# A change to a kernel

A Trainium2 kernel in raw Bass. Each change is traced through the code before it is run; then its result is given, and at the end why.

## The inputs

From the reference program:

~~~python
D_MODEL = 1024
BATCH = 1
SEQ = 512
DEPTH = 2
HEAD_DIM = 64
EPS = 1e-6
N_BRANCH = 3
CONV_WIDTH = D_MODEL
CONV_KERNEL = 31
RET_HEADS = 4
RET_QK_DIM = D_MODEL // RET_HEADS
RET_V_DIM = 2 * RET_QK_DIM
RET_CHUNK = 128
RET_THETA = 10000.0
ATTN_HEADS = D_MODEL // HEAD_DIM
ATTN_KV_HEADS = 4
ATTN_WINDOW = 128
ATTN_BLOCK = 128
ROPE_THETA = 500000.0
ROPE_DIM = HEAD_DIM // 4
IN_SPLITS = (
    2 * CONV_WIDTH,
    CONV_WIDTH,
    RET_HEADS * RET_QK_DIM,
    RET_HEADS * RET_QK_DIM,
    RET_HEADS * RET_V_DIM,
    RET_HEADS * RET_V_DIM,
    ATTN_HEADS * HEAD_DIM,
    ATTN_KV_HEADS * HEAD_DIM,
    ATTN_KV_HEADS * HEAD_DIM,
    ATTN_HEADS * HEAD_DIM,
    N_BRANCH * D_MODEL,
)
IN_WIDTH = sum(IN_SPLITS)
DEPTH_2 = 1
CHUNK = 64
GM_BLOCK = 128
GM_GROUP_DIM = 128
GM_WIDTH = D_MODEL
GM_GROUPS = GM_WIDTH // GM_GROUP_DIM
HG_DK = 128
HG_DV = 128
HG_HEADS = D_MODEL // 128
HG_KWIDTH = HG_HEADS * HG_DK
HG_WIDTH = HG_HEADS * HG_DV
HG_CHUNK = 16
def setup_inputs(seed=0):
    out = dict(first_inputs(seed))
    for name, value in second_inputs(seed + 1).items():
        if name != "x":
            out[name + "_2"] = value
    return out
def setup_inputs(seed=0):
    import zlib
    import numpy as np
    out = dict(_drawn_inputs(seed))
    spreads = {}
    factors = {'conv_b': 3.066,
     'conv_ln_g': 5.144,
     'conv_ln_b': 5.909,
     'q_norm_g': 8.0,
     'k_norm_g': 8.0,
     'attn_sink': 8.0}
    for name, (base, spread) in spreads.items():
        noise = np.random.default_rng([zlib.crc32(name.encode()), seed]).standard_normal(out[name].shape)
        drawn = base * np.exp(spread * noise) if base else spread * noise
        out[name] = __import__('jax').numpy.asarray(drawn.astype(out[name].dtype))
    for name, factor in factors.items():
        out[name] = (out[name] * factor).astype(out[name].dtype)
    return out
~~~

## The kernel

This version passes the check below. Parts that the changes do not touch are left out, as marked.

~~~python
import concourse.bass as bass
from concourse import mybir
from contextlib import ExitStack
P = 128
T = 512
PRIMED = 1
D = 1024
NT = D // P
DEPTH = 2
TAPS = 31
PAD = TAPS // 2
PARTNER = [r + 8 if r < 8 else r - 8 if r < 16 else r for r in range(32)]
# ... lines 13 to 17 left out
VW = T + 2 * PAD
# ... lines 19 to 22 left out
FF_GROUPS = (8, 8, 6)
ALPHA = 2.0 ** 0.25
RMS_EPS = 1e-6
LN_EPS = 1e-5
LAYER_GROUPS = 39
LAYER_USES = 49
GLU, QKV0, RET, RET3, ATT, ATT_OUT, CONV_GATE, CONV_OUT, RET_GATE, W_OUT = (
    (0, 0), (4, 4), (6, 6), (18, 21), (22, 26), (25, 35), (29, 39), (31, 41), (35, 45), (37, 47))
BLOCK_G = DEPTH * LAYER_GROUPS
BLOCK_U = DEPTH * LAYER_USES
HG, GM_V, HG_OUT, GM_U, GM_OUT, MIX_OUT, PLE = (0, 8, 10, 14, 16, 20, 22)
# ... lines 34 to 45 left out
U_A, U_B, U_C, U_VT, U_SG, U_T, U_VF, U_DT = 0, 2048, 4096, 6144, 8192, 10240, 12288, 13312
def build(nc, ins, out, xsave):
    f32, f32r, i16, i32 = mybir.dt.float32, mybir.dt.float32r, mybir.dt.int16, mybir.dt.int32
    A = mybir.ActivationFunctionType
    O = mybir.AluOpType
    AX = mybir.AxisListType.X
    ctx = ExitStack()
    with ctx:
        def sb(name, shape, dt=f32):
            return ctx.enter_context(nc.sbuf_tensor(name, shape, dt))
        raw = sb("raw", [P, 2, NT * P])
        whi = sb("whi", [P, 4, NT * P], f32r)
        wlo = sb("wlo", [P, 4, NT * P], f32r)
        hhi = sb("hhi", [P, NT, T], f32r)
        hlo = sb("hlo", [P, NT, T], f32r)
        zhi = sb("zhi", [P, NT, T], f32r)
        zlo = sb("zlo", [P, NT, T], f32r)
        cv = sb("cv", [P, NT, VW])
        yr = sb("yr", [P, NT, T])
# ... lines 65 to 77 left out
        gem = ctx.enter_context(nc.psum_tensor("gem", [P, 4, T], f32))
        xp = ctx.enter_context(nc.psum_tensor("xp", [P, 4, T], f32))
        H = ((hhi, hlo), (zhi, zlo), (zhi, zlo))
        Z = ((zhi, zlo), (hhi, hlo), (hhi, hlo))
# ... lines 82 to 86 left out
        def scores_of(t, hf):
            return gem[:, hf, :] if t % 2 == 0 else (gem[:, 2, :] if hf == 0 else xp[:, 2, :])
        def spans(c):
            return [(n, slice(i * 2 * P, i * 2 * P + width(n))) for i, n in enumerate(BLOCK_SETS[c])]
# ... lines 91 to 108 left out
        MG, XN = tiles(U_A, 8), tiles(U_C, 8)
# ... lines 110 to 122 left out
        VG = XC = tiles(0, 8)
# ... lines 124 to 135 left out
        EPS64 = rsq[:, 64:65]
        LB, OML, NBF, LBT = lbs[:, 0:8], lbs[:, 8:16], lbs[:, 16:24], lbs[:, 24:40]
        def sem(name):
            return ctx.enter_context(nc.semaphore(name))
        raw_in = [sem(f"raw_in{i}") for i in range(2)]
        hi_done, lo_done, slab_done = sem("hi_done"), sem("lo_done"), sem("slab_done")
        evac = [sem(f"evac{b}") for b in range(4)]
        const_in, x_in, x_out, tab_in, vec_in = (sem(n) for n in ("const_in", "x_in", "x_out", "tab_in", "vec_in"))
        x_first = [sem(f"x_first{i}") for i in range(4)]
        gm_in, gb_in, p_in, out_done = (sem(n) for n in ("gm_in", "gb_in", "p_in", "out_done"))
        consts, passed = sem("consts"), sem("passed")
# ... lines 147 to 153 stand in the diff
        layer_done, out_ready = sem("layer_done"), sem("out_ready")
        lg_ready, dt_arg, dt_ready, roped = sem("lg_ready"), sem("dt_arg"), sem("dt_ready"), sem("roped")
        v_done, v_sums, v_ready, score_done, st_ready = (sem(n) for n in (
            "v_done", "v_sums", "v_ready", "score_done", "st_ready"))
        vt_done, vt_ready = sem("vt_done"), sem("vt_ready")
        pv_done, o_ready, conv_done = sem("pv_done"), sem("o_ready"), sem("conv_done")
        osq, ossq, ovar, orstd = (sem(n) for n in ("osq", "ossq", "ovar", "orstd"))
        a_sq, a_ssq, a_rs, a_kn, a_rope = (sem(n) for n in ("a_sq", "a_ssq", "a_rs", "a_kn", "a_rope"))
        s_done, m_ready, p_exp, r_ready, p_ready0, p_ready1 = (sem(n) for n in (
            "s_done", "m_ready", "p_exp", "r_ready", "p_ready0", "p_ready1"))
        t_done, t_ready, ao_done, ao_read, th_ready = (sem(n) for n in (
            "t_done", "t_ready", "ao_done", "ao_read", "th_ready"))
        csum, cmean, cssq, cvar, crstd, cn, cs = (sem(n) for n in (
            "csum", "cmean", "cssq", "cvar", "crstd", "cn", "cs"))
        lb_arg, lb_exp, lb_ready = (sem(n) for n in ("lb_arg", "lb_exp", "lb_ready"))
        f_ready, lf_ready, scan_done, gap_ready, eb_ready, gap_exp, ke_ready, qd_ready = (sem(n) for n in (
            "f_ready", "lf_ready", "scan_done", "gap_ready", "eb_ready", "gap_exp", "ke_ready", "qd_ready"))
        klev_ready, lev_ready = sem("klev_ready"), sem("lev_ready")
        hg_t, hg_tr, hg_sc, hg_sel, hg_p, hg_up, hg_inter = (sem(n) for n in (
            "hg_t", "hg_tr", "hg_sc", "hg_sel", "hg_p", "hg_up", "hg_inter"))
        hg_osq, hg_var, hg_rstd = sem("hg_osq"), sem("hg_var"), sem("hg_rstd")
        ones_ready = sem("ones_ready")
        merged_in, merged_hi = sem("merged_in"), sem("merged_hi")
        vn_ready, vn_t, vnt_ready, gm_done, gm_read = (sem(n) for n in (
            "vn_ready", "vn_t", "vnt_ready", "gm_done", "gm_read"))
        sg_used = sem("sg_used")
# ... lines 180 to 183 left out
        def _(sp):
            W = ins["slabs"]
            sp.dma_start(raw[:, 0, :], W[0]).then_inc(raw_in[0], 16)
            for i in range(4):
                sp.dma_start(XN[:, 2 * i:2 * i + 2, :], ins["x"][:, 2 * i:2 * i + 2, :]).then_inc(x_first[i], 16)
            sp.dma_start(raw[:, 1, :], W[1]).then_inc(raw_in[1], 16)
            with sp.Fori(1, N_SLABS // 2) as g:
                for s in range(2):
                    sp.wait_ge(lo_done, g * 2 + (s - 1))
                    sp.dma_start(raw[:, s, :], W[g * 2 + s]).then_inc(raw_in[s], 16)
            for n, i in enumerate(LAST_ORDER):
                sp.wait_ge(out_ready, n + 1)
                sp.dma_start(out[i], yr[:, i, :]).then_inc(out_done, 16)
# ... lines 197 to 199 left out
        def _(pool):
# ... lines 201 to 205 left out
            pool.memset(cv[:, :, 0:PAD], 0.0).then_inc(consts, 1)
            pool.memset(cv[:, :, PAD + T:VW], 0.0).then_inc(consts, 1)
            def low(G, k):
                pool.wait_ge(hi_done, G * 4 + (k + 1))
                for h in range(2):
                    c = slice(h * NT * P // 2, (h + 1) * NT * P // 2)
                    part = pool.tensor_tensor(wlo[:, k % 4, c], raw[:, k % 2, c], whi[:, k % 4, c].bitcast(f32),
                                              O.subtract)
                part.then_inc(lo_done, 1)
# ... lines 215 to 231 left out
            for L in range(DEPTH):
# ... lines 233 to 237 left out
                for h in range(2):
                    pool.memset(yr[:, 4 * h:4 * h + 4, :], 0.0).then_inc(yr_clear, 1)
# ... lines 240 to 249 left out
            pool.wait_ge(ds_ready, 1)
            for i in LAST_ORDER[3:]:
                pool.tensor_tensor(cv[:, i, 0:T], cv[:, i, 0:T], DS, O.add).then_inc(far_ready, 1)
        @block.tensor
        def _(pe):
            pe.sem_inc(slab_done, 1)
            pe.wait_ge(consts, 1)
            pe.wait_ge(ones_ready, 1)
            (hhi, hlo), (zhi, zlo) = H[DEPTH], Z[DEPTH]
            def gemm(G, k, outs, first=None):
                pe.wait_ge(lo_done, G * 4 + (k + 1))
                for bank, uses, terms in outs:
                    pe.wait_ge(evac[bank], uses + PRIMED)
                    for n, (r, hi, lo) in enumerate(terms):
                        if first is not None:
                            pe.wait_ge(first[0], first[1] + (n + 1))
                        wh = whi[:, k % 4, r * P:(r + 1) * P]
                        wl = wlo[:, k % 4, r * P:(r + 1) * P]
                        o = gem[:, bank, :]
                        pe.matmul(o, wh, hi, start=(n == 0), stop=False)
# ... lines 270 to 275 stand in the diff
                    gemm(G, k, [(k % 4, uses + (k - k0) // 4, [(r, hi[:, r, :], lo[:, r, :]) for r in range(n)])], first)
                def hslab(G, k, uses, first=None, k0=0):
                    full(G, k, uses, hhi, hlo, first=first, k0=k0)
                def zslab(G, k, uses, first=None, n=NT, k0=0):
                    full(G, k, uses, zhi, zlo, n, first, k0)
                def abreast(G, ks, uses, first, k0=0):
                    for r in range(NT):
                        pe.wait_ge(h_ready, first + (r + 1))
                        for k in ks:
                            if r == 0:
                                pe.wait_ge(lo_done, G * 4 + (k + 1))
                                pe.wait_ge(evac[k % 4], uses + (k - k0) // 4 + PRIMED)
                            wh, wl = (w[:, k % 4, r * P:(r + 1) * P] for w in (whi, wlo))
                            o = gem[:, k % 4, :]
                            pe.matmul(o, wh, hhi[:, r, :], start=(r == 0), stop=False)
                            pe.matmul(o, wh, hlo[:, r, :], start=False, stop=False)
                            mm = pe.matmul(o, wl, hhi[:, r, :], start=False, stop=(r == NT - 1))
                            if r == NT - 1:
                                mm.then_inc(slab_done, 1)
                def half(G, k, uses, first=None):
                    gemm(G, k, [((2 * k + j) % 4, uses + (2 * k + j) // 4,
                                 [(4 * j + r, zhi[:, r, :], zlo[:, r, :]) for r in range(4)]) for j in range(2)], first)
                return hslab, zslab, abreast, half
            def square_sum(n, bank):
                pe.wait_ge(sq_sum, n + 1)
                pe.matmul(xp[:, bank, :], ones[:, :], TT[:, 2, :], start=True, stop=False)
                pe.wait_ge(sq_ready, 8 * n + 8)
                pe.matmul(xp[:, bank, :], ones[:, :], TT[:, 1, :], start=False, stop=True).then_inc(ssq, 1)
# ... lines 304 to 315 left out
            def layer(L):
                g0, u0 = L * LAYER_GROUPS, L * LAYER_USES
                (hhi, hlo), (zhi, zlo) = H[L], Z[L]
                hslab, zslab, abreast, half = forms(L)
                def plain_rows(i, a, b, arriving=False):
                    k = i % 4
                    for r in range(a, b):
                        if arriving:
                            pe.wait_ge(h_ready, L * 16 + (r + 1))
                        if r == 0:
                            pe.wait_ge(lo_done, (g0 + GLU[0]) * 4 + (i + 1))
                            pe.wait_ge(evac[k], u0 + GLU[1] + i // 4 + PRIMED)
                        wh, wl = (w[:, k, r * P:(r + 1) * P] for w in (whi, wlo))
                        pe.matmul(gem[:, k, :], wh, zhi[:, r, :], start=(r == 0), stop=False)
                        pe.matmul(gem[:, k, :], wh, zlo[:, r, :], start=False, stop=False)
                        mm = pe.matmul(gem[:, k, :], wl, zhi[:, r, :], start=False, stop=(r == NT - 1))
                        if r == NT - 1:
                            mm.then_inc(slab_done, 1)
# ... lines 334 to 350 left out
                for k in range(4):
                    hslab(g0 + GLU[0] + n0, k, u0 + GLU[1] + n0, (h_ready, L * 16 + 8) if k == 0 else None)
                with pe.Fori(n0 + 1, 4) as it:
                    for k in range(4):
                        hslab(g0 + (it + GLU[0]), k, u0 + (it + GLU[1]))
                def values(G, u):
                    for s in range(4):
                        pe.wait_ge(lo_done, G * 4 + (4 + s + 1))
                        for tb in range(4):
                            if s == 0:
                                pe.wait_ge(evac[tb], u + 1 + PRIMED)
                            o, c = gem[:, tb, :], slice(tb * P, (tb + 1) * P)
                            for kt in range(2):
                                wh, wl = (w[:, s, kt * T:(kt + 1) * T] for w in (whi, wlo))
                                k = 2 * s + kt
                                pe.matmul(o, hhi[:, k, c], wh, start=(k == 0), stop=False)
                                pe.matmul(o, hhi[:, k, c], wl, start=False, stop=False)
                                mm = pe.matmul(o, hlo[:, k, c], wh, start=False, stop=(k == NT - 1))
                            if s == 3 and tb < 3:
                                mm.then_inc(v_done, 1)
                        mm.then_inc(slab_done, 1)
# ... lines 372 to 457 left out
                def rows(k, a, b):
                    bank, use = (k, u) if k < 4 else (3, u + (k - 3))
                    for r in range(a, b):
                        if r == 0:
                            pe.wait_ge(lo_done, G * 4 + (k + 1))
                            pe.wait_ge(evac[bank], use + PRIMED)
                        wh, wl = (w[:, k % 4, r * P:(r + 1) * P] for w in (whi, wlo))
# ... lines 465 to 468 left out
                        if r == NT - 1:
                            mm.then_inc(slab_done, 1)
                def qk(t):
# ... lines 472 to 482 left out
                    for n, cols in spans(c):
                        lo, hi = max(n - 1, 0), min(n + 2, 4)
                        for hf in range(2):
                            rows = slice(hf * 64, hf * 64 + 64)
                            mm = pe.matmul(scores_of(t, hf)[:, cols], QR[p][rows, n * P:(n + 1) * P],
                                           KA[rows, pr, lo * P:hi * P], start=True, stop=True)
                    mm.then_inc(s_done, 1)
                def turn_p(t):
# ... lines 491 to 499 left out
                    for hf in range(2):
                        if t:
                            pe.wait_ge(t_ready, L * 48 + (t - 1) * 2 + hf + 1)
                        for b in range(4 if c == 0 else 3):
                            cols = slice(b * P, (b + 1) * P)
                            mm = pe.transpose(xp[:, hf, cols], PB[c][hf][:, cols], ident[:, :])
                        mm.then_inc(t_done, 1)
                def a_pv(t):
# ... lines 508 to 512 left out
                    for n, cols in spans(c):
                        lo, hi = max(n - 1, 0), min(n + 2, 4)
                        for j in range(lo, hi):
                            at = cols.start + (j - lo) * P
                            for hf in range(2):
                                d = slice(hf * 64, hf * 64 + 64)
                                mm = pe.matmul(xp[d, 3, n * P:(n + 1) * P],
                                               VTA[:, j, pr * P + hf * 64:pr * P + hf * 64 + 64], PT[t % 2][hf][:, at:at + P],
                                               start=(j == lo), stop=(j == hi - 1))
# ... lines 522 to 546 left out
                G, u = g0 + ATT_OUT[0], u0 + ATT_OUT[1]
# ... lines 548 to 569 left out
                    hslab(G, 2, u)
                    zslab(G, 3, u)
                pe.wait_ge(cssq, L + 1)
                pe.matmul(xp[:, 1, :], ones[:, :], TT[:, 0, :], start=True, stop=True).then_inc(cvar, 1)
                with pe.Fori(0, 2) as it:
                    for k in range(4):
                        hslab(g0 + (it + CONV_GATE[0]), k, u0 + (it + CONV_GATE[1]))
                with pe.Fori(0, 4) as it:
                    branch_out(g0 + (it + CONV_OUT[0]), u0 + (it + CONV_OUT[1]), (z_ready, L * 40 + 24 + PRIMED))
                with pe.Fori(0, 2) as it:
# ... lines 580 to 585 stand in the diff
                        mean_sum(0)
            for L in range(DEPTH):
                layer(L)
            shifted_sums(0, XN[:, 7, :])
            hslab, zslab, abreast, half = forms(DEPTH)
            G, u = BLOCK_G + HG, BLOCK_U + HG
            abreast(G, range(3), u, 16 * DEPTH)
            hslab(G, 3, u)
            def head_products(p, G, u, cuts):
                def rows(a, b):
                    for n in range(a, b):
                        k, r = n // NT, n % NT
                        if r == 0:
                            pe.wait_ge(lo_done, G * 4 + (k + 1))
                            pe.wait_ge(evac[k], u + PRIMED)
                        wh, wl = (w[:, k, r * P:(r + 1) * P] for w in (whi, wlo))
                        pe.matmul(gem[:, k, :], wh, hhi[:, r, :], start=(r == 0), stop=False)
                        pe.matmul(gem[:, k, :], wh, hlo[:, r, :], start=False, stop=False)
                        mm = pe.matmul(gem[:, k, :], wl, hhi[:, r, :], start=False, stop=(r == NT - 1))
                        if r == NT - 1:
                            mm.then_inc(slab_done, 1)
                def score(bank, keys, queries):
                    for tb in range(4):
                        c = slice(tb * P, (tb + 1) * P)
                        mm = pe.matmul(xp[:, bank, c], keys[:, c], queries[:, c], start=True, stop=True)
                    return mm
                def corners(bank, w, keys, queries):
                    for at in range(0, T, 2 * w):
                        k = at % P
                        mm = pe.matmul(xp[k:k + w, bank, at + w:at + 2 * w], keys[:, at:at + w],
# ... lines 616 to 619 left out
                pe.wait_ge(evac[1], BLOCK_U + 1 + p + PRIMED)
                for n, src in enumerate((KES[P], VFH)):
# ... lines 622 to 637 left out
                for tb in range(4):
                    c = slice(tb * P, (tb + 1) * P)
# ... lines 640 to 642 left out
                for tb in range(1, 4):
                    c = slice(tb * P, (tb + 1) * P)
# ... lines 645 to 651 left out
            head_products(0, BLOCK_G + 1, BLOCK_U + 1, (14, 16, 18, 23, 27))
            head_products(1, BLOCK_G + 2, BLOCK_U + 2, (0, 11, 15, 19, 24))
            head_products(2, BLOCK_G + 3, BLOCK_U + 3, (0, 9, 13, 17, 22))
            with pe.Fori(3, 7) as p:
                head_products(p, BLOCK_G + 1 + p, BLOCK_U + 1 + p, (0, 6, 11, 15, 20))
            Gv, uv = BLOCK_G + GM_V, BLOCK_U + GM_V
# ... lines 658 to 660 left out
            Go, uo = BLOCK_G + HG_OUT, BLOCK_U + HG_OUT
# ... lines 662 to 666 left out
            Z0 = DEPTH * 40
            branch_out(Go, uo, (z_ready, Z0 + PRIMED))
# ... lines 669 to 681 left out
            for i in range(NT):
                hslab(BLOCK_G + GM_U, i, BLOCK_U + GM_U)
                pe.wait_ge(vn_ready, i + 1)
                for tb in range(4):
                    mm = pe.transpose(xp[:, i % 2, tb * P:(tb + 1) * P], VG[:, i, tb * P:(tb + 1) * P], ident[:, :])
                mm.then_inc(vn_t, 1)
                if i:
                    spatial(i - 1)
            spatial(7)
            with pe.Fori(0, 4) as it:
# ... lines 692 to 697 stand in the diff
                    mean_sum(2)
            Gp, up = BLOCK_G + PLE, BLOCK_U + PLE
            for k in range(2):
                pe.wait_ge(lo_done, Gp * 4 + (k + 1))
                pe.wait_ge(h_ready, 16 * DEPTH + 10)
                for j in range(4):
                    pe.wait_ge(evac[j], up + k + PRIMED)
                    for r in range(2):
                        wh, wl = (w[:, k, (2 * j + r) * P:(2 * j + r + 1) * P] for w in (whi, wlo))
                        o = gem[:, j, :]
                        pe.matmul(o, wh, zhi[:, r, :], start=(r == 0), stop=False)
                        pe.matmul(o, wh, zlo[:, r, :], start=False, stop=False)
                        mm = pe.matmul(o, wl, zhi[:, r, :], start=False, stop=(r == 1))
                    if j == 3:
                        mm.then_inc(slab_done, 1)
                    if k == 0 and j == 1:
                        shifted_sums(2, XC[:, 7, :])
            abreast(Gp, range(2, 5), up + 2, 16 * DEPTH + 10, k0=2)
            for k in range(5, 10):
                hslab(Gp, k, up + 2, k0=2)
            m0, z0 = 0, Z0 + 24
            for n in FF_GROUPS:
                with pe.Fori(0, n // 2) as it:
                    for k in range(2, 6):
# ... lines 722 to 727 stand in the diff
                        mean_sum(3)
                m0, z0 = m0 + 8, z0 + n
            shifted_sums(3, cv[:, 7, 0:T])
        @block.scalar
        def _(act):
            for b in range(4):
                act.sem_inc(evac[b], 1)
            act.sem_inc(hg_rstd, 1)
            act.dma_start(vec[:, :], ins["vecs"][0]).then_inc(vec_in, 16)
            for n, (dst, name) in enumerate(((ident, "ident"), (blk64, "blk64"), (amask, "amask"),
# ... lines 738 to 740 left out
            def high(G, k, free=True):
                act.wait_ge(raw_in[k % 2], G * 32 + 16 * (k // 2 + 1))
                if free:
                    act.wait_ge(slab_done, G * 4 + (k - 3) + PRIMED)
                act.activation(whi[:, k % 4, :], raw[:, k % 2, :], A.Copy).then_inc(hi_done, 1)
            def tick(G, k):
                high(G, k + 3)
                act.wait_ge(slab_done, G * 4 + (k + 1) + PRIMED)
            def read(k, dst, func, bias=0.0, scale=1.0, bank=None):
                b = k % 4 if bank is None else bank
                act.activation(dst, gem[:, b, :], func, bias=bias, scale=scale).then_inc(evac[b], 1)
# ... lines 752 to 764 left out
            def shifted_root(n):
                act.wait_ge(ln_off, (0, None, 1, 2)[n] + 1)
                act.activation(DSQ, xp[:, 1, :], A.Square, scale=1.0 / D).then_inc(ln_dsq, 1)
                if n == 3:
                    act.activation(DS, xp[:, 1, :], A.Copy, scale=-1.0 / D).then_inc(ds_ready, 1)
# ... lines 770 to 780 left out
            def ln_whole(i, src, gcol, count):
                act.activation(yr[:, i, :], src, A.Identity, bias=vec2[:, gcol + NT + i:gcol + NT + i + 1])\
                    .then_inc(count, 1)
            def plain_high(L, i):
                act.activation(Z[L][0][:, i, :], XN[:, i, :], A.Copy, scale=vec[:, C_NORM + i:C_NORM + i + 1])\
# ... lines 786 to 790 left out
            for i in range(NT):
                if i % 2 == 0:
                    act.wait_ge(x_first[i // 2], 16)
                square(0, i, XN[:, i, :])
# ... lines 795 to 800 left out
            def layer(L):
                g0, u0 = L * LAYER_GROUPS, L * LAYER_USES
                act.wait_ge(consts, 7)
                high(g0 + GLU[0], 3)
# ... lines 805 to 814 left out
                def scaled_gate(k):
                    act.wait_ge(evac[k + 1], u0 + GLU[1] + PRIMED)
                    act.wait_ge(scaled, L * PLAIN + k + 1)
                    read(k, SG[:, k // 2, :], A.Sigmoid)
                G = g0 + GLU[0]
# ... lines 820 to 830 left out
                act.wait_ge(slab_done, G * 4 + 4 + PRIMED)
                with act.Fori(PLAIN // 4, 4) as it:
                    for k in range(4):
                        tick(g0 + (it + GLU[0]), k)
                        if k % 2 == 0:
                            act.wait_ge(evac[k + 1], u0 + (it + GLU[1]) + PRIMED)
# ... lines 837 to 845 left out
                def values(G, hd):
                    for k in range(4):
                        high(G, 4 + k + 3)
                    for tb in range(4):
                        if tb < 3:
                            act.wait_ge(v_done, L * 12 + hd * 3 + (tb + 1))
                        else:
                            act.wait_ge(slab_done, G * 4 + 8 + PRIMED)
# ... lines 854 to 964 left out
                for k in range(1, 4):
# ... lines 966 to 969 left out
                    act.wait_ge(slab_done, G * 4 + (k + 1) + PRIMED)
# ... lines 971 to 973 left out
                for t in range(1, 27):
# ... lines 975 to 980 left out
                    if t % 3 == 2 and t < 24:
                        act.wait_ge(slab_done, G * 4 + (4 + p + 1) + PRIMED)
                        act.activation(TH, gem[:, 3, :], A.Tanh, scale=0.5).then_inc(th_ready, 1)
# ... lines 984 to 994 left out
                act.dma_start(XN, xsave[L] if L else ins["x"]).then_inc(x_in, 16)
                def att_gates(it, done=0):
                    for k in range(4):
                        if k >= done:
                            high(Ga + it, k + 3)
                        act.wait_ge(slab_done, (Ga + it) * 4 + (k + 1) + PRIMED)
# ... lines 1001 to 1011 left out
                def merged(use):
                    act.wait_ge(evac[1], u0 + use + PRIMED)
                    act.wait_ge(evac[3], u0 + use + PRIMED)
# ... lines 1015 to 1042 left out
                for b in range(4):
                    act.wait_ge(evac[b], u0 + RET_GATE[1] + 2 + PRIMED)
# ... lines 1045 to 1050 left out
                for i in range(NT):
                    high(g0 + W_OUT[0] + i // 4, i % 4 + 3)
                    if L < DEPTH - 1:
                        act.wait_ge(evac[i % 4], u0 + W_OUT[1] + i // 4 + 1 + PRIMED)
# ... lines 1055 to 1061 left out
                if L < DEPTH - 1:
                    act.wait_ge(layer_done, L + 1 + PRIMED)
                    act.dma_start(xsave[L + 1], XN).then_inc(x_out, 16)
# ... lines 1065 to 1077 left out
            def el_f(G, hd, first=False):
                act.preload_act_table(A.Sigmoid)
                if first:
                    act.wait_ge(slab_done, G * 4 + 1 + PRIMED)
# ... lines 1082 to 1113 left out
            act.wait_ge(slab_done, G * 4 + 2 + PRIMED)
# ... lines 1115 to 1160 left out
            G, u = BLOCK_G + HG_OUT, BLOCK_U + HG_OUT
# ... lines 1162 to 1174 left out
            for i in range(NT):
                tick(BLOCK_G + GM_U, i)
                read(i, cv[:, i, 0:T], A.Gelu_apprx_tanh, bias=col(B_IN, i))
                act.wait_ge(vn_t, i + 1)
                act.activation(VNT[:, i % 2, :], xp[:, i % 2, :], A.Copy).then_inc(vnt_ready, 1)
            u = BLOCK_U + GM_OUT
# ... lines 1181 to 1183 left out
            with act.Fori(0, 3) as it:
                gates2(BLOCK_G + (it + GM_OUT), BLOCK_U + (it + GM_OUT), lambda r: col(B_IN + 48, it * 2 + r))
            G, u = BLOCK_G + GM_OUT + 3, BLOCK_U + GM_OUT + 3
# ... lines 1187 to 1194 left out
            for i in range(NT):
                high(BLOCK_G + MIX_OUT + i // 4, i % 4 + 3)
                for j in LN_TURNS[i]:
                    centered(2, j, XC[:, j, :])
            Gp, up = BLOCK_G + PLE, BLOCK_U + PLE
            act.wait_ge(z_ready, DEPTH * 40 + 24 + PRIMED)
            high(Gp, 3)
            shifted_root(2)
            act.wait_ge(slab_done, Gp * 4 + 1 + PRIMED)
            read(0, PL[:, 0, :], A.Copy)
            high(Gp, 4)
            read(1, PL[:, 1, :], A.Copy)
            ln_high(2, 0, XC[:, 0, :], B_LN1)
            read(2, PL[:, 2, :], A.Copy)
            ln_high(2, 1, XC[:, 1, :], B_LN1)
            read(3, PL[:, 3, :], A.Copy)
            ln_high(2, 2, XC[:, 2, :], B_LN1)
            act.wait_ge(slab_done, Gp * 4 + 2 + PRIMED)
            for j in (2, 3, 0, 1):
                read(j, PL[:, 4 + j, :], A.Copy)
            for i in range(3, NT):
                ln_high(2, i, XC[:, i, :], B_LN1)
                ln_whole(i - 3, XC[:, i - 3, :], B_LN1, ln_out)
            for i in range(5, NT):
                ln_whole(i, XC[:, i, :], B_LN1, ln_out)
            act.preload_act_table(A.Sigmoid)
            for k in range(2, 10):
                tick(Gp, k)
                act.wait_ge(sg_used, max(k - 2 - 3, 0) + PRIMED)
                read(k, SGB[:, k % 4, :], A.Sigmoid, bias=col(B_PLE, k - 2))
            m0 = 0
            act.preload_act_table(A.Silu)
            for g, n in enumerate(FF_GROUPS):
                with act.Fori(0, n // 2) as it:
                    for k in range(2, 6):
                        Gf = Gp + (it + (2 + m0 // 4))
                        tick(Gf, k)
                        if k % 2 == 0:
                            act.wait_ge(z_ready, it * 2 + (DEPTH * 40 + 24 + sum(FF_GROUPS[:g])) + PRIMED)
                            act.wait_ge(sg_used, 8 + PRIMED)
                            read(k, SGB[:, (k - 2) // 2, :], A.Silu)
                m0 += 2 * n
                if g < 2:
                    with act.Fori(0, 2) as it:
                        for k in range(2, 6):
                            high(Gp + (it + (2 + m0 // 4)), k + 3)
                else:
                    log_exp()
                    for i in range(NT):
                        if i < 5:
                            high(Gp + (2 + m0 // 4), i + 5)
                        for j in LN_TURNS[i]:
                            centered(3, j, cv[:, j, 0:T])
                m0 += 8
            shifted_root(3)
            for n, i in enumerate(LAST_ORDER):
                act.wait_ge(ln_mul, 16 + n + 1)
                ln_whole(i, cv[:, i, 0:T], B_LN2, out_ready)
        @block.vector
        def _(dve):
            tt, ts, stt = dve.tensor_tensor, dve.tensor_scalar, dve.scalar_tensor_tensor
            dve.sem_inc(z_ready, 1)
            dve.sem_inc(ke_ready, 1)
            dve.sem_inc(qd_ready, 1)
            dve.sem_inc(sg_used, 1)
            dve.sem_inc(layer_done, 1)
            dve.wait_ge(consts, 7)
            (hhi, hlo), (zhi, zlo) = H[DEPTH], Z[DEPTH]
            def split(hi, lo, src, count):
                dve.tensor_copy(hi, src)
                dve.drain()
# ... lines 1266 to 1271 stand in the diff
                tt(TT[:, 2, :], TT[:, 2, :], TT[:, i % 2, :], O.add).then_inc(sq_added if i < 6 else sq_sum, 1)
            def ln_tiles(n, src, make, off):
                def lessened(x, by):
                    return stt(x, xp[:, 0, :], -4.0 / (D * by), x, O.mult, O.add)
                def made(i):
                    make(i).then_inc(ln_cent, 1)
                    dve.drain().then_inc(evac[ln_bank(n, i)], 1)
                for i in range(3):
                    make(i).then_inc(evac[ln_bank(n, i)], 1)
                    dve.drain()
# ... lines 1282 to 1299 left out
            def ln_shift(src, i):
                stt(src(i), xp[:, 1, :], -1.0 / D, src(i), O.mult, O.add)
            def ln_times(src, i, gcol):
                stt(src(i), src(i), vec2[:, gcol + i:gcol + i + 1], ROOT, O.mult, O.mult).then_inc(ln_mul, 1)
            def ln_root(n, src):
                m = (0, None, 1, 2)[n]
                dve.wait_ge(ln_dsq, m + 1)
                if n == 3:
                    dve.wait_ge(ds_ready, 1)
                ln_shift(src, 0)
                dve.wait_ge(ssq, DEPTH + n + 1)
                stt(VAR, xp[:, 2, :], 1.0 / D, DSQ, O.mult, O.subtract).then_inc(ln_var, 1)
# ... lines 1312 to 1315 left out
            def ln_halves(n, src, gcol):
                def rest(i):
                    dve.wait_ge(ln_hi, (0, None, 8)[n] + i + 1)
                    stt(H[DEPTH][1][:, i, :], src(i), vec2[:, gcol + NT + i:gcol + NT + i + 1],
# ... lines 1320 to 1329 left out
            def ln_last(src, gcol):
                for i in range(3):
                    ln_times(src, i, gcol)
                for n, i in enumerate(LAST_ORDER[3:]):
                    dve.wait_ge(far_ready, n + 1)
                    ln_times(src, i, gcol)
            def plain_split(L, i):
                g = vec[:, C_NORM + i:C_NORM + i + 1]
                hi, lo = (t[:, i, :] for t in Z[L])
                dve.wait_ge(p_hi, L * 8 + i + 1)
                stt(lo, XN[:, i, :], g, hi.bitcast(f32), O.mult, O.subtract).then_inc(h_ready, 1)
# ... lines 1341 to 1347 left out
            def layer(L):
                g0, u0 = L * LAYER_GROUPS, L * LAYER_USES
                (hhi, hlo), (zhi, zlo) = H[L], Z[L]
                def product(G, k):
                    dve.wait_ge(slab_done, G * 4 + (k + 1) + PRIMED)
                def normed(tiles):
# ... lines 1354 to 1356 left out
                    for i in tiles:
                        dve.drain()
                        stt(xp[:, 1 + i % 2, :], XN[:, i, :], vec[:, C_NORM + i:C_NORM + i + 1], ROOT, O.mult, O.mult)\
# ... lines 1360 to 1363 left out
                def scale(slabs):
                    for i in slabs:
                        product(g0 + GLU[0] + i // 4, i % 4)
                        o = gem[:, i % 4, :]
                        tt(o, o, RS, O.mult).then_inc(scaled, 1)
                def early_conv(first, end):
                    for i in range(first // TAPS, -(-end // TAPS)):
                        a, b = max(first - i * TAPS, 0), min(end - i * TAPS, TAPS)
                        dve.drain()
                        for n in range(a, b):
                            acc, v, w = xp[:, n % 2, :], cv[:, i, n:n + T], vec[:, C_DW + i * TAPS + n:C_DW + i * TAPS + n + 1]
# ... lines 1375 to 1383 left out
                def glu(i):
                    k = i % 4
                    product(g0 + GLU[0] + i // 4, k)
                    dve.wait_ge(evac[k - 1], u0 + GLU[1] + i // 4 + 1 + PRIMED)
                    dve.drain()
                    tt(cv[:, i // 2, PAD:PAD + T], gem[:, k, :], SG[:, k // 2, :], O.mult).then_inc(evac[k], 1)
# ... lines 1390 to 1428 left out
                def decay_arg(hd):
# ... lines 1430 to 1434 left out
                    stt(DT, dist[:, :], bwd, U[:, U_T:U_T + 896], O.mult, O.min).then_inc(dt_arg, 1)
# ... lines 1436 to 1453 left out
                def sum_squares(hd):
# ... lines 1455 to 1463 left out
                    tt(zlo[:, 7, :], TT[:, 2, :], zhi[:, 7, :].bitcast(f32), O.subtract).then_inc(ossq, 1)
# ... lines 1465 to 1474 left out
                def gated(hd):
                    dve.drain()
                    dve.wait_ge(orstd, L * 4 + hd + 1)
                    for v in range(0, 4, 2):
# ... lines 1479 to 1484 left out
                        for w in (v, v + 1):
                            tt(zlo[:, w, :], OT[:, w, :], zhi[:, w, :].bitcast(f32), O.subtract).then_inc(z_ready, 1)
                def add_out(G, u, ks=range(4)):
                    for k in ks:
                        product(G, k)
                        for j in range(2):
                            b, o = (2 * k + j) % 4, 2 * k + j
                            tt(yr[:, o, :], gem[:, b, :], yr[:, o, :], O.add).then_inc(evac[b], 1)
# ... lines 1493 to 1526 left out
                def a_normed(n):
                    x = NORMED[n]
                    dve.wait_ge(a_rs, L * 10 + n + 1)
                    stt(x, x, vec[:, C_KG:C_KG + 1], RS, O.mult, O.mult).then_inc(a_kn, 1)
# ... lines 1531 to 1562 left out
                def maxes(t):
# ... lines 1564 to 1566 left out
                    for hf in range(2):
                        for b, (n, cols) in enumerate(spans(c)):
                            lo = P if n == 0 else 0
# ... lines 1570 to 1583 left out
                def normalise(t):
# ... lines 1585 to 1594 left out
                    for hf in range(2):
                        for b, (n, cols) in enumerate(spans(0)):
# ... lines 1597 to 1599 left out
                def gate(p):
                    dve.wait_ge(th_ready, L * 8 + (p + 1))
                    stt(SG[:, p % 2, :], TH, 1.0, gem[:, 3, :], O.add, O.mult).then_inc(evac[3], 1)
                def gated_head(p):
                    dve.wait_ge(ao_done, L * 24 + (3 * p + 3))
                    dve.drain()
                    stt(ZT[p % 2], xp[:, 3, :], 0.5, SG[:, p % 2, :], O.mult, O.mult).then_inc(ao_read, 1)
                def head_split(p):
                    split(zhi[:, p, :], zlo[:, p, :], ZT[p % 2], z_ready)
# ... lines 1609 to 1631 left out
                y = [cv[:, i, PAD:PAD + T] for i in range(NT)]
# ... lines 1633 to 1638 left out
                G, u = g0 + ATT_OUT[0], u0 + ATT_OUT[1]
                sum8(lambda i: y[i], TT[:, 0, :]).then_inc(csum, 1)
                def merge_first(it):
                    for k in (2, 3):
                        product(G + it, k)
                        dve.wait_ge(evac[k - 2], u + it + 1 + PRIMED)
                        tt(MG[:, it * 2 + (k - 2), :], gem[:, k, :], SG[:, k - 2, :], O.mult)\
# ... lines 1646 to 1649 left out
                for i in range(NT):
                    stt(y[i], xp[:, 0, :], -1.0 / D, y[i], O.mult, O.add)
# ... lines 1652 to 1662 left out
                with dve.Fori(0, 2) as it:
                    for k in range(4):
                        i = it * 4 + k
                        tt(TT[:, k % 2, :], cv[:, i, PAD:PAD + T], RS, O.mult).then_inc(cn, 1)
                        product(g0 + (it + CONV_GATE[0]), k)
                        dve.wait_ge(evac[k], u0 + (it + CONV_GATE[1] + 1) + PRIMED)
# ... lines 1669 to 1671 left out
                        split(zhi[:, i, :], zlo[:, i, :], TT[:, 2 + k % 2, :], z_ready)
                        dve.drain()
                with dve.Fori(0, 4) as it:
                    for k in (1, 3):
                        i = it * 2 + k // 2
                        product(g0 + (it + CONV_OUT[0]), k)
                        dve.wait_ge(evac[k - 1], u0 + (it + CONV_OUT[1] + 1) + PRIMED)
                        tt(TT[:, k // 2, :], gem[:, k, :], SG[:, k // 2, :], O.mult).then_inc(evac[k], 1)
                        dve.drain()
                        tt(MG[:, i, :], MG[:, i, :], TT[:, k // 2, :], O.add)
                        dve.drain()
                with dve.Fori(0, 2) as it:
                    for k in range(4):
                        i = it * 4 + k
                        dve.wait_ge(evac[k], u0 + (it + RET_GATE[1] + 1) + PRIMED)
                        tt(TT[:, k % 2, :], yr[:, i, :], SG[:, k, :], O.mult)
                        dve.drain()
                        tt(TT[:, k % 2, :], MG[:, i, :], TT[:, k % 2, :], O.add)
                        dve.drain()
                        split(zhi[:, i, :], zlo[:, i, :], TT[:, k % 2, :], z_ready)
# ... lines 1692 to 1697 stand in the diff
                    dve.wait_ge(vec_in, (L + 1) * 16 + 16)
                    for i in range(NT):
                        residual(i).then_inc(evac[i % 4], 1)
                        dve.drain()
                        if 0 < i < 7:
                            add_square(L + 1, i)
                        plain_split(L + 1, i)
                    dve.drain().then_inc(layer_done, 1)
                else:
                    ln_tiles(0, lambda i: XN[:, i, :], residual, lambda i: (XN[:, i, :], 1.0))
# ... lines 1708 to 1711 left out
            def product(G, k):
                dve.wait_ge(slab_done, G * 4 + (k + 1) + PRIMED)
# ... lines 1714 to 1719 left out
            ln_root(0, lambda i: XN[:, i, :])
            ln_halves(0, lambda i: XN[:, i, :], B_LN0)
# ... lines 1722 to 1732 left out
            BU = BLOCK_U + HG
# ... lines 1734 to 1746 left out
            def el_k(hd):
                dve.wait_ge(eb_ready, hd + 1)
                stt(KD, F2, lcol(OML, hd), ENB, O.mult, O.mult).then_inc(ke_ready, 1)
                dve.wait_ge(gap_exp, hd + 1)
                stt(KE, F2, lcol(OML, hd), E3, O.mult, O.mult).then_inc(ke_ready, 1)
# ... lines 1752 to 1792 left out
            def update(p):
# ... lines 1794 to 1796 left out
                for tb in (1, 2):
                    last = stt(SS[:, tb, :], SS[:, tb - 1, :], DEC[P][:, tb:tb + 1], xp[:, 2, tb * P:(tb + 1) * P],
# ... lines 1799 to 1802 left out
            def head_end(p):
                dve.wait_ge(hg_rstd, p + 1 + PRIMED)
                stt(OH, OH, col(B_OG, p), RS, O.mult, O.mult)
                dve.drain()
                tt(HT, OH, cv[:, p, 0:T], O.mult)
                dve.drain()
                split(zhi[:, p, :], zlo[:, p, :], HT, z_ready)
# ... lines 1810 to 1824 left out
            def merge(G, u, tile, first, ks=(1, 3)):
                for k in ks:
                    product(G, k)
                    dve.wait_ge(evac[k - 1], u + 1 + PRIMED)
                    m = MG2[:, tile(k // 2), :]
                    if first:
                        tt(m, gem[:, k, :], SGB[:, k // 2, :], O.mult).then_inc(evac[k], 1)
                    else:
                        tt(TT[:, k // 2, :], gem[:, k, :], SGB[:, k // 2, :], O.mult).then_inc(evac[k], 1)
# ... lines 1834 to 1836 left out
            G, u = BLOCK_G + HG_OUT, BLOCK_U + HG_OUT
            for i in range(4):
                dve.wait_ge(evac[i], BLOCK_U + GM_V + 2 + PRIMED)
# ... lines 1840 to 1846 left out
            for i in range(NT):
                stt(VG[:, i, :], xp[:, 0, :], -1.0 / D, VG[:, i, :], O.mult, O.add).then_inc(ln_cent, 1)
# ... lines 1849 to 1862 left out
            for i in range(NT):
# ... lines 1864 to 1867 left out
                dve.wait_ge(evac[i % 4], BLOCK_U + GM_U + i // 4 + 1 + PRIMED)
                tt(TT[:, 1, :], TT[:, 0, :], cv[:, i, 0:T], O.mult)
                dve.drain()
                split(zhi[:, i, :], zlo[:, i, :], TT[:, 1, :], z_ready)
                dve.drain()
            with dve.Fori(0, 3) as it:
                merge(BLOCK_G + (it + GM_OUT), BLOCK_U + (it + GM_OUT), lambda r: it * 2 + r, False)
            G, u = BLOCK_G + GM_OUT + 3, BLOCK_U + GM_OUT + 3
            merge(G, u, lambda r: 6 + r, False, (1,))
            dve.drain().then_inc(merged_in, 1)
            product(G, 2)
            for i in range(7):
                dve.wait_ge(merged_hi, i + 1)
                tt(hlo[:, i, :], MG2[:, i, :], hhi[:, i, :].bitcast(f32), O.subtract).then_inc(z_ready, 1)
            merge(G, u, lambda r: 6 + r, False, (3,))
            split(hhi[:, 7, :], hlo[:, 7, :], MG2[:, 7, :], z_ready)
            dve.wait_ge(p_in, 16)
# ... lines 1885 to 1890 stand in the diff
            Gp, up = BLOCK_G + PLE, BLOCK_U + PLE
            ln_root(2, lambda i: XC[:, i, :])
            ln_halves(2, lambda i: XC[:, i, :], B_LN1)
            for k in range(2, 10):
                i = k - 2
                dve.wait_ge(evac[k % 4], up + 3 + (k - 2) // 4 + PRIMED)
                tt(TT[:, k % 2, :], SGB[:, k % 4, :], PL[:, i, :], O.mult).then_inc(sg_used, 1)
                dve.drain()
                stt(cv[:, i, 0:T], yr[:, i, :], ALPHA, TT[:, k % 2, :], O.mult, O.add)
                dve.drain()
            m0, z0 = 0, 0
            for n in FF_GROUPS:
                with dve.Fori(0, n // 2) as it:
                    G, u = Gp + (it + (2 + m0 // 4)), up + (it + (4 + m0 // 4))
                    for k in (3, 5):
                        product(G, k)
                        dve.wait_ge(evac[(k - 1) % 4], u + 1 + PRIMED)
                        j = (k - 3) // 2
                        tt(TT[:, j, :], gem[:, k % 4, :], SGB[:, j, :], O.mult).then_inc(evac[k % 4], 1)
                        dve.drain()
                        split(zhi[:, it * 2 + j, :], zlo[:, it * 2 + j, :], TT[:, j, :], z_ready)
                        dve.drain()
# ... lines 1913 to 1920 stand in the diff
                        added(i).then_inc(evac[(2 + i) % 4], 1)
                    dve.drain()
                else:
                    ln_tiles(3, lambda i: cv[:, i, 0:T], added, lambda i: (cv[:, i, 0:T], 1.0))
                m0 += 8
            ln_root(3, lambda i: cv[:, i, 0:T])
            ln_last(lambda i: cv[:, i, 0:T], B_LN2)
def _matmul_layout(m, cols=None):
    k, n = m.shape
    return m.reshape(k // P, P, n // P, P).transpose(2, 1, 0, 3)
def kernel(**inputs):
# ... lines 1932 to 2003 left out
    for n in FF_GROUPS:
# ... lines 2005 to 2069 left out
~~~

## The check

Each version is built for the chip and then run in the instruction-level simulator with its race detector on. The run must end, and the outputs must be finite and agree with the reference within bounds. A version can fail by a data race, a semaphore race, a deadlock, NaN or inf, wrong values, a read of memory that it has not written, or a refusal by the build. The simulator fills memory that was never written with NaN and refuses most reads of bytes that still belong to an earlier tile. The race detector takes semaphore waits and drains, with what follows from them, as order. Queue order serves between TensorE's matmuls and transposes, except in the row-tile case below; on another engine it does not order a compute instruction's write after an earlier compute instruction's read, whatever the distance. It also counts as data races, when nothing orders them, two engines on one PSUM bank and 32-partition quadrant, reads included; two matmuls from different row tiles of one tiling mode into one bank and quadrant; and two Pool instructions in which different Q7 cores both read or both write the same 16 partitions, the cores being counted from each operand's start partition. A wait on an engine's compute instruction covers its earlier compute instructions. Most reads of SBUF or PSUM bytes last written under another tensor's name are refused, padding included.

## Change 1, to the kernel above

~~~diff
--- before.py
+++ after.py
@@ -147,7 +147,7 @@
         sq_ready, sq_added, sq_sum, ssq, rstd = (sem(n) for n in ("sq_ready", "sq_added", "sq_sum", "ssq", "rstd"))
         ln_part, ln_mean, ln_cent, ln_rest, ln_off, ln_dsq, ln_var, ln_mul, ln_hi, ln_out = (sem(n) for n in (
             "ln_part", "ln_mean", "ln_cent", "ln_rest", "ln_off", "ln_dsq", "ln_var", "ln_mul", "ln_hi", "ln_out"))
-        ds_ready, far_ready = sem("ds_ready"), sem("far_ready")
+        ds_ready, far_ready, half_done = sem("ds_ready"), sem("far_ready"), sem("half_done")
         h_ready, z_ready = sem("h_ready"), sem("z_ready")
         rs_ready, scaled, yr_clear = sem("rs_ready"), sem("scaled"), sem("yr_clear")
         p_hi, n_made, n_hi = sem("p_hi"), sem("n_made"), sem("n_hi")
@@ -270,6 +270,19 @@
                         pe.matmul(o, wh, lo, start=False, stop=False)
                         mm = pe.matmul(o, wl, hi, start=False, stop=(n == len(terms) - 1))
                 mm.then_inc(slab_done, 1)
+            def column_halves(G, k, bank, uses, terms):
+                pe.wait_ge(lo_done, G * 4 + (k + 1))
+                pe.wait_ge(evac[bank], uses + PRIMED)
+                for h in range(2):
+                    c = slice(h * T // 2, (h + 1) * T // 2)
+                    o = gem[:, bank, c]
+                    for n, (r, hi, lo) in enumerate(terms):
+                        wh = whi[:, k % 4, r * P:(r + 1) * P]
+                        wl = wlo[:, k % 4, r * P:(r + 1) * P]
+                        pe.matmul(o, wh, hi[:, c], start=(n == 0), stop=False)
+                        pe.matmul(o, wh, lo[:, c], start=False, stop=False)
+                        mm = pe.matmul(o, wl, hi[:, c], start=False, stop=(n == len(terms) - 1))
+                    mm.then_inc(slab_done if h else half_done, 1)
             def forms(n):
                 (hhi, hlo), (zhi, zlo) = H[n], Z[n]
                 def full(G, k, uses, hi, lo, n=NT, first=None, k0=0):
@@ -580,6 +593,10 @@
                     for k in range(4):
                         hslab(g0 + (it + RET_GATE[0]), k, u0 + (it + RET_GATE[1]))
                 for i in range(NT):
+                    if L == DEPTH - 1 and i == 7:
+                        column_halves(g0 + W_OUT[0] + 1, 3, 3, u0 + W_OUT[1] + 1,
+                                      [(r, zhi[:, r, :], zlo[:, r, :]) for r in range(NT)])
+                        continue
                     zslab(g0 + W_OUT[0] + i // 4, i % 4, u0 + W_OUT[1] + i // 4,
                           (z_ready, L * 40 + 32 + PRIMED) if i == 0 else None)
                     if L == DEPTH - 1 and i == 2:
@@ -692,6 +709,9 @@
                 branch_out(BLOCK_G + (it + GM_OUT), BLOCK_U + (it + GM_OUT), (z_ready, Z0 + 8 + PRIMED))
             merged = [(r, hhi[:, r, :], hlo[:, r, :]) for r in range(NT)]
             for i in range(NT):
+                if i == 7:
+                    column_halves(BLOCK_G + MIX_OUT + 1, 3, 3, BLOCK_U + MIX_OUT + 1, merged)
+                    continue
                 gemm(BLOCK_G + MIX_OUT + i // 4, i % 4, [(i % 4, BLOCK_U + MIX_OUT + i // 4, merged)],
                      (z_ready, Z0 + 16 + PRIMED) if i == 0 else None)
                 if i == 2:
@@ -722,6 +742,10 @@
                         hslab(Gp + (it + (2 + m0 // 4)), k, up + (it + (4 + m0 // 4)), k0=2)
                 m0 += 2 * n
                 for i in range(NT):
+                    if z0 + n == Z0 + 24 + sum(FF_GROUPS) and i == 7:
+                        column_halves(Gp + (2 + m0 // 4) + 1, 5, 1, up + (4 + m0 // 4) + 1,
+                                      [(r, zhi[:, r, :], zlo[:, r, :]) for r in range(n)])
+                        continue
                     zslab(Gp + (2 + m0 // 4) + i // 4, 2 + i % 4, up + (4 + m0 // 4) + i // 4,
                           (z_ready, z0 + PRIMED) if i == 0 else None, n, k0=2)
                     if z0 + n == Z0 + 24 + sum(FF_GROUPS) and i == 2:
@@ -1266,6 +1290,7 @@
                 tt(lo, src, hi.bitcast(f32), O.subtract).then_inc(count, 1)
             def ln_bank(n, i):
                 return (2 + i if n == 3 else i) % 4
+            HALF = T // 2
             def add_square(n, i):
                 dve.drain()
                 dve.wait_ge(sq_ready, 8 * n + i + 1)
@@ -1692,6 +1717,11 @@
                         dve.drain()
                 dve.wait_ge(x_in, L * 16 + 16)
                 def residual(i):
+                    if L == DEPTH - 1 and i == 7:
+                        dve.wait_ge(half_done, 1)
+                        tt(XN[:, i, 0:HALF], gem[:, 3, 0:HALF], XN[:, i, 0:HALF], O.add)
+                        product(g0 + W_OUT[0] + 1, 3)
+                        return tt(XN[:, i, HALF:T], gem[:, 3, HALF:T], XN[:, i, HALF:T], O.add)
                     product(g0 + W_OUT[0] + i // 4, i % 4)
                     return tt(XN[:, i, :], gem[:, i % 4, :], XN[:, i, :], O.add)
                 if L < DEPTH - 1:
@@ -1885,6 +1915,11 @@
             for i in range(2):
                 split(zhi[:, i, :], zlo[:, i, :], GW2[:, i, :], h_ready)
             def mixed(i):
+                if i == 7:
+                    dve.wait_ge(half_done, 2)
+                    stt(XC[:, i, 0:HALF], yr[:, i, 0:HALF], ALPHA, gem[:, 3, 0:HALF], O.mult, O.add)
+                    product(BLOCK_G + MIX_OUT + 1, 3)
+                    return stt(XC[:, i, HALF:T], yr[:, i, HALF:T], ALPHA, gem[:, 3, HALF:T], O.mult, O.add)
                 product(BLOCK_G + MIX_OUT + i // 4, i % 4)
                 return stt(XC[:, i, :], yr[:, i, :], ALPHA, gem[:, i % 4, :], O.mult, O.add)
             ln_tiles(2, lambda i: XC[:, i, :], mixed, lambda i: (yr[:, i, :], ALPHA))
@@ -1913,8 +1948,13 @@
                 m0 += 2 * n
                 def added(i):
                     k = 2 + i % 4
+                    y = cv[:, i, 0:T]
+                    if m0 + 8 == 2 * sum(FF_GROUPS) + 24 and i == 7:
+                        dve.wait_ge(half_done, 3)
+                        tt(y[:, 0:HALF], gem[:, 1, 0:HALF], y[:, 0:HALF], O.add)
+                        product(Gp + (2 + m0 // 4) + 1, 5)
+                        return tt(y[:, HALF:T], gem[:, 1, HALF:T], y[:, HALF:T], O.add)
                     product(Gp + (2 + m0 // 4) + i // 4, k)
-                    y = cv[:, i, 0:T]
                     return tt(y, gem[:, k % 4, :], y, O.add)
                 if m0 + 8 < 2 * sum(FF_GROUPS) + 24:
                     for i in range(NT):
~~~

### Trace

**Step 1. Hunks in order.**
- H1: declares the semaphore `half_done`.
- H2: adds PE helper `column_halves`. It writes `gem[:, bank, c]` in two column halves, reads `whi`/`wlo[:, k % 4]` and `hi`/`lo[:, c]`, waits on `lo_done` and `evac[bank]`, increments `half_done` after h=0 and `slab_done` after h=1.
- H3: layer L=1, W_OUT tile i=7 uses `column_halves` with k=3, bank 3, operands `zhi`/`zlo`.
- H4: MIX_OUT tile i=7 uses it with k=3, bank 3, terms `merged`.
- H5: last FF group, tile i=7 uses it with k=5, bank 1, n terms.
- H6: adds `HALF = T // 2` = 256 on the DVE side.
- H7: `residual(7)` at L=1 waits `half_done >= 1`, reads `gem[:, 3, 0:256]`, writes `XN`; then waits `slab_done` and does columns 256:512.
- H8: `mixed(7)` does the same on `half_done >= 2`, bank 3, writing `XC`, reading `yr`.
- H9: `added(7)` in the last FF group does the same on `half_done >= 3`, bank 1, writing `cv`; `y` is defined earlier.

**Step 2. PSUM geometry.** `gem` is `[P, 4, T]` f32. One row `gem[:, b, :]` is 512 × 4 = 2048 bytes per partition, one full bank. Columns 0:256 are bytes 0 to 1023 of that row, and columns 256:512 are bytes 1024 to 2047. Both halves therefore lie in one bank. The weights are `[128, 128]`, so each matmul writes all 128 partitions, all four quadrants.

**Step 3. Indices and waits against the replaced calls.**
- H3: the old call for i=7 was `zslab(g0+37+1, 3, u0+47+1)`; `full` gives bank 3 % 4 = 3 and uses `u0+48 + 3//4` = u0+48. With L=1, g0=39, u0=49: G=77, uses=97. New waits: `lo_done >= 77*4+4 = 312`, `evac[3] >= 98`. These equal the old ones.
- H4: G = 78+20+1 = 99, uses = 98+20+1 = 119, bank 3: the old `gemm` call at i=7 gave the same.
- H5: m0 runs 0 → 16 → 24 → 40 → 48 → 60. Gp = 100, up = 120. G = 100+(2+15)+1 = 118, k = 2+3 = 5, bank 5 % 4 = 1, uses = 120+(4+15)+1 + (5−2)//4 = 140. The new call passes 118, 5, 1, 140. The guard `z0 + n == Z0+24+22` holds only for the third group.

`first` was `None` for i=7 in all three, so no `z_ready` wait is lost. The `continue` skips only `i == 2` branches, which are false at i=7. The indices match.

**Step 4. Semaphore counts.** Can a count drift or a wait be left unmet? `slab_done` still gets one increment per slab, on the last matmul of h=1, so every `G*4 + (k+1) + PRIMED` wait keeps its meaning: 313, 401 and 479 for the three places. The high-half copy `high` waits on `slab_done` before it overwrites `whi`, and that increment still follows the last read of the weights, including the h=1 re-read. `half_done` is incremented three times, by PE alone, in program order, from Python loops outside any `Fori`: 1, 2, 3. The DVE guard in H9: m0 = 60, 60+8 = 68 = 2·22+24, true only in the last group. Each wait value has a single increment that meets it, provided `ln_tiles` calls `make(7)`; lines 1282 to 1299 are left out. No deadlock or semaphore race follows from the printed lines.

**Step 5. Written bits.** Does `start=True` of h=1 spoil the first half? The Trainium skill, "PSUM — Partial Sum Buffer", states that a first matmul clears the bits of the whole bank on the written quadrants but not the data, and that unwritten bytes stay readable. The h=0 group has issued all 3·8 = 24 matmuls (18 for n=6) before h=1 starts, since the loop `for h in range(2)` encloses the term loop. No later matmul accumulates onto columns 0:256. The two groups are never open together, and the first half keeps its sum.

**Step 6. Operand legality.** The moving operands `hi[:, c]` are `[128, 256]` f32r slices starting at element 0 or 256; the output is 256 fp32 columns within one bank. Each new `tt` and `stt` has one PSUM input (`gem`) and writes f32 into SBUF. All operands start at partition 0. No new tensor is allocated, and one semaphore is added to 124, against the 256 on the core, of which some are reserved. The bytes read in `XN`, `yr` and `cv` are those the old full-width instruction read, under the same names.

**Step 7. DVE neighbours.** The two half instructions write disjoint columns, `XN[:, 7, 0:256]` and `XN[:, 7, 256:512]`, and neither reads what the other writes. The returned instruction is the second one; `made` attaches `ln_cent` to it and `dve.drain().then_inc(evac[...])` follows. A wait on that instruction covers the earlier half by the check's own rule. `ln_bank(3, 7)` = 9 % 4 = 1 agrees with H9. Readers of the finished tile remain ordered.

**Step 8. First-half read against second-half writes, H3 with H7.** PE sequence on bank 3:
- 24 matmuls into `gem[:, 3, 0:256]`, the last with `then_inc(half_done, 1)`;
- at once, with no wait in between, 24 matmuls into `gem[:, 3, 256:512]`, the last with `then_inc(slab_done, 1)`.

DVE sequence: `dve.wait_ge(half_done, 1)`, then `tt(XN[:, i, 0:HALF], gem[:, 3, 0:HALF], XN[:, i, 0:HALF], O.add)`.

Is this read ordered after the h=1 writes? Its only new wait is `half_done >= 1`, which covers the h=0 matmuls and earlier. `product(g0 + W_OUT[0] + 1, 3)` comes after the read. Earlier `product` waits reach `slab_done >= 312` (i=6), which precedes this slab.

Are the h=1 writes ordered after the read? Both PE waits, `lo_done >= 312` and `evac[3] >= 98`, stand before the `h` loop. Nothing inside the loop waits, and the read increments nothing.

The DVE read of bank 3 and the PE writes to bank 3 are thus unordered, on all four quadrants. The same skill page states that two engines on one bank and quadrant collide even when their columns are disjoint, and that the guard must be by bank, not by address. The check counts exactly this pairing as a data race.

**Step 9. Remaining places.** H4 with H8: the `stt` reading `gem[:, 3, 0:HALF]` follows `half_done >= 2` while PE writes `gem[:, 3, 256:512]` until `slab_done` reaches 401. H5 with H9: the `tt` reading `gem[:, 1, 0:HALF]` follows `half_done >= 3` while 18 matmuls write the other half of bank 1. Both repeat the conflict of step 8, later in the run.

**Step 10. Forecast.** The build should accept the kernel (step 6), counts hold (steps 3, 4) and the sums are intact (step 5). The missing order of step 8 does not depend on the schedule: no wait or drain links the first-half read with the second-half matmuls in either direction. It is met first at layer 1, W_OUT tile 7, bank 3 of `gem`; the MIX_OUT and last-FF cases rank behind it. The run is expected to fail with a data race, a PSUM bank conflict between TensorE and VectorE.

Verdict before the run: it fails with a data race (chance of passing: 3 in 100).

### Result

The version failed with a data race.

~~~text
PsumBankConflict: PSUM bank conflict (core 0): DVE READ(gem) and the earlier PE WRITE(gem) both use PSUM bank 3, partitions 0-31, and nothing orders them: the earlier instruction is PE instruction #8581 and engine DVE is only synchronized with PE instructions through #8557.
Prior Instruction I-7325 :  PE Matmult out=[dt.float32@gem_set+1792:[[2048, 128], [1, 256]]] in=[dt.float32r@hhi_set+3840:[[4096, 128], [1, 256]], dt.float32r@wlo_set+3968:[[4096, 128], [1, 128]]] start_tensor_calc=False stop_tensor_calc=True tile_size=(128, 128) tile_position=(0, 0)  update:S[slab_done]++1
Current Instruction I-17914 : DVE TensorTensor wait:S[half_done]>=1 out=[dt.float32@U_set+7680:[[14208, 128], [1, 256]]] in=[dt.float32@gem_set+1536:[[2048, 128], [1, 256]], dt.float32@U_set+7680:[[14208, 128], [1, 256]]] op=AluOpType.add 
~~~

## Trying a fix

Steps 8 and 9 found this. The `DVE` read waits only for `half_done` >= 1, hence is synchronized through #8557, while #8581 writes `gem` bank 3. The halves need different banks at all three sites. Bank 2, or 0 in the last feed-forward group, becomes free after tile 6.

~~~diff
--- before.py
+++ after.py
@@ -273,8 +273,9 @@
             def column_halves(G, k, bank, uses, terms):
                 pe.wait_ge(lo_done, G * 4 + (k + 1))
-                pe.wait_ge(evac[bank], uses + PRIMED)
                 for h in range(2):
+                    b = (bank - h) % 4
+                    pe.wait_ge(evac[b], uses + h + PRIMED)
                     c = slice(h * T // 2, (h + 1) * T // 2)
-                    o = gem[:, bank, c]
+                    o = gem[:, b, c]
                     for n, (r, hi, lo) in enumerate(terms):
                         wh = whi[:, k % 4, r * P:(r + 1) * P]
@@ -1722,5 +1723,5 @@
                         tt(XN[:, i, 0:HALF], gem[:, 3, 0:HALF], XN[:, i, 0:HALF], O.add)
                         product(g0 + W_OUT[0] + 1, 3)
-                        return tt(XN[:, i, HALF:T], gem[:, 3, HALF:T], XN[:, i, HALF:T], O.add)
+                        return tt(XN[:, i, HALF:T], gem[:, 2, HALF:T], XN[:, i, HALF:T], O.add)
                     product(g0 + W_OUT[0] + i // 4, i % 4)
                     return tt(XN[:, i, :], gem[:, i % 4, :], XN[:, i, :], O.add)
@@ -1920,5 +1921,5 @@
                     stt(XC[:, i, 0:HALF], yr[:, i, 0:HALF], ALPHA, gem[:, 3, 0:HALF], O.mult, O.add)
                     product(BLOCK_G + MIX_OUT + 1, 3)
-                    return stt(XC[:, i, HALF:T], yr[:, i, HALF:T], ALPHA, gem[:, 3, HALF:T], O.mult, O.add)
+                    return stt(XC[:, i, HALF:T], yr[:, i, HALF:T], ALPHA, gem[:, 2, HALF:T], O.mult, O.add)
                 product(BLOCK_G + MIX_OUT + i // 4, i % 4)
                 return stt(XC[:, i, :], yr[:, i, :], ALPHA, gem[:, i % 4, :], O.mult, O.add)
@@ -1954,5 +1955,5 @@
                         tt(y[:, 0:HALF], gem[:, 1, 0:HALF], y[:, 0:HALF], O.add)
                         product(Gp + (2 + m0 // 4) + 1, 5)
-                        return tt(y[:, HALF:T], gem[:, 1, HALF:T], y[:, HALF:T], O.add)
+                        return tt(y[:, HALF:T], gem[:, 0, HALF:T], y[:, HALF:T], O.add)
                     product(Gp + (2 + m0 // 4) + i // 4, k)
                     return tt(y, gem[:, k % 4, :], y, O.add)
~~~

The second half waits for tile 6's `evac`, counts 99, 121 and 141 with `PRIMED`, and writes the bank that tile 6 used. Reuse is the risk: `abreast` waits for `h_ready` first, and in `PLE` bank 2 follows `shifted_sums(2, XC[:, 7, :])`, whose left-out wait likely covers the `mixed(7)` reads. The last group has no later `gem` write. A deferred `evac` for tile 6 inside `ln_tiles` would deadlock, but `made` makes that unlikely. Chance of passing: 86 in 100.

The patched version passed the check.

The run passed: each half now has its own bank, so the fault is cured and the early half read stays. The patched version was not run on a chip. What is given up is overlap: the h=1 matmuls wait until tile 6 is evacuated. The forecast's "99, 121 and 141 with `PRIMED`" is wrong in its last count: 140 + 1 + 1 = 142. The orders in `shifted_sums` and `ln_tiles` were guesses at left-out lines, and the pass shows no fault in them.

## Why change 1 failed

The deciding rule is printed in the check and stated by the Trainium skill, "PSUM — Partial Sum Buffer": two engines must not use one bank and quadrant unordered, disjoint columns included. In the passing kernel, `product(...)` waited on `slab_done` before any read of the tile's bank, and that increment came with the last matmul into it.

On a chip the results would be at risk too (not run): the page reports `PSUM_COLLISION`, status 1004, and mostly wrong data for colliding reads.

The trace in hindsight. Step 8 decided it, on the geometry of step 2, and both hold.

Step 3's "`full` gives bank 3 % 4" and the body of step 7's `made` hold from printed lines; that tile 7 goes through `made` rests on left-out lines. Step 4 rested on `ln_tiles` calling `make(7)` in left-out lines; I-17914 settles that for L=1. Step 8's `slab_done >= 312` for i=6 assumed the call order in those same lines. The result settles step 6: the build accepts the kernel. The repeats of step 9 (`mixed(7)`, `added(7)`) were not reached in the failing run; the patched version has neither, since all three calls send h=1 to the bank of tile 6, which is 2, 2 and 0.

To carry over. When a change splits a matmul output into column parts so that VectorE can read one part early, work out the bank of each part: a read ordered only by the first part's semaphore collides with matmuls still writing the same bank and quadrant, whatever the columns. A part moved to another bank must be ordered after that bank's last reader, by a wait of its own or one already there, and the bank's next writer must be ordered after the new read.
